# A change to a kernel

A Trainium2 kernel in raw Bass. Each change is traced through the code before it is run; then its result is given, and at the end why.

## The inputs

From the reference program:

~~~python
D_MODEL = 1024
BATCH = 1
SEQ = 256
DEPTH = 2
CTX_LEN = 256
GRID_W = 64
MIX_WIDTH = D_MODEL
A_WIDTH = MIX_WIDTH // 2
A_GROUPS = 4
A_GROUP_CH = A_WIDTH // A_GROUPS
A_CHUNK = 128
NA_HEADS = 8
NA_HEAD_DIM = (MIX_WIDTH - A_WIDTH) // NA_HEADS
NA_WIDTH = NA_HEADS * NA_HEAD_DIM
NA_WIN_ROWS = 8
NA_WIN_COLS = 16
O_NA_Q = 2 * A_WIDTH
O_NA_K = O_NA_Q + NA_WIDTH
O_NA_V = O_NA_K + NA_WIDTH
AB_IN_WIDTH = O_NA_V + NA_WIDTH
FN_WIDTH = MIX_WIDTH // 2
FN_GROUPS = 4
FN_GROUP_CH = FN_WIDTH // FN_GROUPS
GLA_HEADS = 4
GLA_VAL_WIDTH = MIX_WIDTH - FN_WIDTH
GLA_KEY_WIDTH = GLA_VAL_WIDTH // 2
GLA_DK = GLA_KEY_WIDTH // GLA_HEADS
GLA_DV = GLA_VAL_WIDTH // GLA_HEADS
GLA_LOW_RANK = 16
GLA_GATE_TEMP = 16.0
GLA_CHUNK = 64
O_Q = FN_WIDTH
O_K = O_Q + GLA_KEY_WIDTH
O_V = O_K + GLA_KEY_WIDTH
O_G = O_V + GLA_VAL_WIDTH
O_A = O_G + GLA_VAL_WIDTH
CD_IN_WIDTH = O_A + 2 * GLA_LOW_RANK
FFN_HIDDEN = -(-8 * D_MODEL // (3 * 256)) * 256
ROPE_BASE = 10000.0
RMS_EPS = 1e-6
def setup_inputs(seed=0):
    out = dict(first_inputs(seed))
    for name, value in second_inputs(seed + 1).items():
        if name != "x":
            out[name + "_2"] = value
    return out
def setup_inputs(seed=0):
    import zlib
    import numpy as np
    out = dict(_drawn_inputs(seed))
    spreads = {}
    factors = {'ab_sgu_norm_w': 4.17,
     'ab_sgu_b': 4.471,
     'ab_rel_bias': 4.228,
     'cd_decay_b_fwd': 5.575,
     'cd_decay_b_bwd': 6.329,
     'cd_head_norm_w': 4.107,
     'ev_ckv_gain_2': 6.802,
     'ev_sinks_2': 52.553,
     'od_pe_k_2': 37.632,
     'od_pe_v_2': 4.453}
    for name, (base, spread) in spreads.items():
        noise = np.random.default_rng([zlib.crc32(name.encode()), seed]).standard_normal(out[name].shape)
        drawn = base * np.exp(spread * noise) if base else spread * noise
        out[name] = jnp.asarray(drawn.astype(out[name].dtype))
    for name, factor in factors.items():
        out[name] = (out[name] * factor).astype(out[name].dtype)
    return out
~~~

## The kernel

This version passes the check below. Parts that the changes do not touch are left out, as marked.

~~~python
from contextlib import ExitStack
import itertools
import math
import numpy as np
import concourse.bass as bass
from concourse import mybir
# ... lines 7 to 12 stand in the diff
P = 128
D = 1024
DC = D // P
SEQ = 256
CTX = 256
TT = SEQ + CTX
FFN = 2816
FC = FFN // P
EXPERTS = 8
FE = 3584
NEG = -1e30
RMS_EPS = 1e-6
LN_EPS = 1e-5
ALPHA = 4 ** 0.25
TILES = 16
SLOT = TILES * P
RING = 6
BANKS = 8
FB = 4
SMALL = [
    ("c2", DC * 2), ("ada_b", 192), ("norm_mix_w", 4 * DC), ("norm_ffn_w", 4 * DC), ("sgu_norm_w", 4),
    ("ident", P), ("ones", P), ("eps", 2), ("final_norm_w", DC), ("ln_g", 6 * DC), ("ln_b", 6 * DC), ("ckv_gain", 1), ("decay_b", 4), ("head_norm_w", 1),
    ("rot", P), ("cos", SEQ), ("sin", SEQ),
    ("dft_ch", 2 * P), ("dft_cos", 2 * SEQ), ("dft_nsin", 2 * SEQ),
    ("w_idx", DC * 8), ("w_router", DC * EXPERTS), ("w_gates", DC * 48), ("w_lowrank", DC * 32),
    ("w_decay", 2 * 256), ("w_uk", 4 * P), ("w_uv", 8 * 64), ("w2_k", 64), ("w2_v", 64), ("pe_k", 32), ("pe_v", 32),
    ("sinks", 8), ("tri", 2 * P), ("chunk_start", TT), ("expert_id", EXPERTS), ("cmp_row_ok", 2),
    ("slot_id", P), ("earlier", P), ("fold", 32),
]
COL, _at = {}, 0
for _name, _w in SMALL:
    COL[_name] = (_at, _w)
    _at += _w
N_SMALL = _at
N_EARLY = COL["final_norm_w"][0]
ARENA = 25440
PASSES = 2
MB = FE // P // FB
LN_EVENTS = 6 * DC
SLOTS_ADA = 16 * DC // TILES
ADA_FIRST = [(0, n) for n in range(16, 40)]
ADA_OUT = [(1, n) for n in range(7, 15)]
LOOP_TWO, LOOP_ONE = 3, 6
ADA_LOOP = [divmod(40 + LOOP_TWO * i + j, 48) if j < LOOP_TWO else (1, 16 + LOOP_ONE * i + j - LOOP_TWO)
            for i in range(5) for j in range(LOOP_TWO + LOOP_ONE)]
ADA_REST = [(1, n) for n in (15, 46, 47)]
ADA_CHUNKS = ADA_FIRST + ADA_OUT + ADA_LOOP + ADA_REST
FIRST_RING, LATE_RING = 3, 3
AB_AT = SLOTS_ADA
SLOTS_FFN = FC * 3 * DC // TILES
SLOTS_MOE = EXPERTS * (FE // P) * 3 * DC // TILES
SLOTS_EXPERT = SLOTS_MOE // EXPERTS
FFN_AT = [SLOTS_ADA + 10 + 4]
FFN_AT.append(FFN_AT[0] + SLOTS_FFN + 8 + 4 + 4)
FFN_AT.append(FFN_AT[1] + SLOTS_FFN + 8 + 4 + 4 + 4)
HIGH_AHEAD, LOW_AHEAD = 3, 2
N_SLOTS = SLOTS_ADA + 10 + 4 + SLOTS_FFN + 8 + 4 + SLOTS_FFN + 8 + 4 + 8 + SLOTS_FFN + 7 + 4 + 4 + 8 + SLOTS_MOE
class Tally:
    def __init__(self):
        self.count, self.per, self.i = {}, {}, None
    def up(self, name, n=1):
        self.count[name] = self.count.get(name, 0) + n
        v = self.count[name]
        return v + self.i * self.per[name] if self.i is not None and name in self.per else v
    def enter(self, i, per):
        self.i, self.per, self.before = i, per, dict(self.count)
    def leave(self, times):
        for name, n in list(self.count.items()):
            step = n - self.before.get(name, 0)
            assert step == self.per.get(name, 0), (name, step, self.per.get(name))
            self.count[name] = n + step * (times - 1)
        self.i = None
def build(nc, stream, ada_stream, c_rows, small, x_t, ctx_t, mem_t, ab_bias, sgu, t5_bias, band_bias, cmp_bias, out):
    with ExitStack() as ctx:
        def sb(name, cols, dt=F32):
            return ctx.enter_context(nc.sbuf_tensor(name, [P, cols], dt))
        sems = {}
        def sem(name):
            if name not in sems:
                sems[name] = ctx.enter_context(nc.semaphore(name))
            return sems[name]
        with ExitStack() as plain:
            ring, hs, arena = (plain.enter_context(nc.sbuf_tensor(name, [P, cols], F32)) for name, cols in (
# ... lines 96 to 101 stand in the diff
        consts = sb("consts", N_SMALL)
        mod = sb("mod", 2 * 48 * 2)
        mod_scale = sb("mod_scale", 2 * 2 * DC * 2)
        silu_c = sb("silu_c", 2 * DC)
        rstd = sb("rstd", TT)
        mean = sb("mean", SEQ // 4)
        stats = sb("stats", 96)
        whole = sb("whole_numbers", 16, U32)
        PS = [ctx.enter_context(nc.psum_tensor(f"bank{i}", [P, 512], F32)) for i in range(BANKS)]
        xv = xs[:, :].rearrange("p (c t) -> p c t", c=DC)
        hv = hs[:, :].rearrange("p (c t) -> p c t", c=DC)
        h_part = hs_part[:, :].rearrange("p (c t) -> p c t", c=DC)
        modv = mod[:, :].rearrange("p (l n s) -> p l n s", l=2, n=48)
        scalev = mod_scale[:, :].rearrange("p (l m c s) -> p l m c s", l=2, m=2, c=DC)
        def small_at(name, pattern=None, **dims):
            a, w = COL[name]
            v = consts[:, a:a + w]
            return v.rearrange(pattern, **dims) if pattern else v
        ident, ones = small_at("ident"), small_at("ones")
        def area(at, cols, pattern=None, **dims):
            assert at + cols <= ARENA, (at, cols)
            v = arena[:, at:at + cols]
            return v.rearrange(pattern, **dims) if pattern else v
        def part_area(at, cols, pattern=None, **dims):
            v = arena_part[:, at:at + cols]
            return v.rearrange(pattern, **dims) if pattern else v
        def shift(l, m, c, s):
            return modv[:, l, 24 * m + c, s:s + 1]
        def gain(l, m, c, s):
            return modv[:, l, 24 * m + 16 + c, s:s + 1]
        T5, BAND, CMPB = ARENA - 6656, ARENA - 2560, ARENA - 512
        t5v = area(T5, 4096, "p (h k) -> p h k", h=16)
        bandv = area(BAND, 2048, "p (h k) -> p h k", h=8)
        cmpv = area(CMPB, 512, "p (q h n) -> p q h n", q=2, h=16)
        STEP = 1032
        AT = T5 - 3 * STEP - 2048 - 1024 - 144
        pt_buf = [area(AT + 3 * STEP + 512 * i, 512) for i in range(4)]
        pt_cmp = [[area(AT + 3 * STEP + 2048 + 512 * t + 256 * u, 256) for u in range(2)] for t in range(2)]
        att_stats = area(AT + 3 * STEP + 3072, 144, "p (i k n) -> p i k n", i=3, k=3)
        sqv = area(0, DC * TT, "p (c t) -> p c t", c=DC)
        ada_row = area(4096, 2048)
        CHUNK = 1024
        rows_first, rows_late = (area(at, 2048, "p (s k) -> p s k", s=2) for at in (20320, 17920))
        junk_first, junk_late = area(10240, CHUNK), area(19968, CHUNK)
        chunks_first = [area(22368 + CHUNK * i, CHUNK) for i in range(FIRST_RING)]
        chunks_late = [area(20992 + CHUNK * i, CHUNK) for i in range(LATE_RING)]
        uT = area(0, 2048, "p (g t) -> p g t", g=4)
        v_tok = area(2048, 2048, "p (t c) -> p t c", t=4)
        qT = area(4096, 2048, "p (c t) -> p c t", c=4)
        kT = area(6144, 2048, "p (c t) -> p c t", c=4)
        v_att = area(8192, 2048, "p (t c) -> p t c", t=4)
        gate_tmp = area(18784, 512)
        v_junk = rstd[:, :]
        AB_BIAS = ARENA - 5120
        ab_biasv = area(AB_BIAS, 4096, "p (h q k) -> p h q k", h=8, q=2)
        sgu_w = area(AB_BIAS + 4096, 512, "p (g q) -> p g q", g=4)
        sgu_b = area(AB_BIAS + 4608, 512, "p (g q) -> p g q", g=4)
        ab_high = part_area(11264, 4096, "p (c t) -> p c t", c=DC)
        mixed_high = part_area(2048, 4096, "p (c t) -> p c t", c=DC)
        ab_slot_high = {AB_AT + n: part_area(15360 + SLOT * (n % 2), SLOT) for n in range(10)}
        out_slot_high = {AB_AT + 10 + n: part_area(at, SLOT) for n, at in enumerate((10240, 6144, 0, 6144))}
        sq_out = area(8192, DC * TT, "p (c t) -> p c t", c=DC)
        in_high = part_area(0, 4096, "p (c t) -> p c t", c=DC)
        act_buf = area(17408, 512)
        act_low = part_area(4096, 2048, "p (f t) -> p f t", f=FB)
        act_high = part_area(6144, 2048, "p (f t) -> p f t", f=FB)
        down_acc = area(8192, 4096, "p (c t) -> p c t", c=DC)
        silu_buf = [area(12288 + 512 * i, 512) for i in range(2)]
        slot_high = [part_area(13312 + SLOT * i, SLOT) for i in range(2)]
        next_high = part_area(10240, DC * SEQ, "p (c t) -> p c t", c=DC)
        cd_high = part_area(6144, DC * TT, "p (c t) -> p c t", c=DC)
        lowrank_high, lowrank_low = (part_area(12288 + 256 * i, 256, "p (c n) -> p c n", c=DC) for i in range(2))
        def next_slot_high(j, slots, at=8192):
            first = FFN_AT[j] + SLOTS_FFN
            highs = {first + 1 + i: slot_high[(first + i) % 2] for i in range(slots - 1)}
            return highs | {first: part_area(at, SLOT)}
        cd_slot_high = next_slot_high(0, 8, 10240)
        EV_OUT, OD_OUT = FFN_AT[2] - 8, FFN_AT[2] + SLOTS_FFN + 11
        ev_out_high = {EV_OUT + n: part_area(at, SLOT) for n, at in enumerate((0, 4352, 13312, 0))}
        od_out_high = {OD_OUT + n: part_area(at, SLOT) for n, at in enumerate((8192, 10240, 15360, 8192))}
        ev_mixed, od_mixed = (part_area(at, DC * SEQ, "p (c t) -> p c t", c=DC) for at in (6400, 13312))
        ev_slot_high, od_slot_high = next_slot_high(1, 8), next_slot_high(2, 7)
        GA = 0
        def ga(cols, pattern=None, **dims):
# ... lines 186 to 238 left out
        x_tok_high = part_area(0, 2048, "p (t e) -> p t e", t=2)
        x_tok_low = part_area(2048, 2048, "p (t e) -> p t e", t=2)
        x_e_high, x_e_low = (hs_part[:, at:at + 2048].rearrange("p (c s) -> p c s", c=DC) for at in (0, 2048))
        acc_high, acc_low = part_area(4096, 1024), part_area(5120, 1024)
        e_high = [part_area(6144 + 512 * i, 512, "p (f s) -> p f s", f=FB) for i in range(2)]
        e_low = [part_area(7168 + 512 * i, 512, "p (f s) -> p f s", f=FB) for i in range(2)]
        e_silu = [area(8192 + 512 * i, 512) for i in range(2)]
        e_hid = [area(9216 + 512 * i, 512) for i in range(2)]
        pick_T = part_area(10240, 512, "p (e t) -> p e t", e=2)
        slot_gate = area(10752, 2)
        pick = part_area(11264, 512, "p (t s) -> p t s", t=2)
        moe_high = [part_area(12288 + SLOT * i, SLOT) for i in range(RING)]
# ... lines 251 to 269 left out
        def moe_slot(n):
            r = (FIRST + n) % RING
            return slice(r * SLOT, (r + 1) * SLOT), moe_high[r]
        X2 = slice(0, SEQ)
        block = ctx.enter_context(nc.Block())
# ... lines 275 to 284 left out
        class Book(Tally):
# ... lines 286 to 312 left out
            def _nth(self, turn):
                b, n = self._turn(turn)
                if self.t_i is not None:
# ... lines 316 to 333 left out
            def leave(self, times):
                assert [n - m for n, m in zip(self.filled_in, self.begun)] == self.per_bank, self.filled_in
                self.t_i = None
                if not isinstance(times, int):
                    self.extra, self.after_loop = times - 1, self.first
# ... lines 339 to 341 left out
                for k in range(1, times):
                    self.order += [(b, n + k * self.per_bank[b]) for b, n in once]
                self.filled_in = [n + (times - 1) * per for n, per in zip(self.filled_in, self.per_bank)]
                super().leave(times)
        class Weights:
            def __init__(self, book):
                self.book, self.t, self.i, self.per = book, 0, None, 0
            def landed(self):
                n = self.t // TILES
                v = 16 * (n // RING + 1)
                if self.i is not None:
                    v = v + self.i * (16 * self.per // RING)
                self.book.eng.wait_ge(sem(f"slot_landed{n % RING}"), v)
            def tiles(self, n=1):
# ... lines 356 to 358 left out
                at = self.t // TILES % RING * SLOT + self.t % TILES * P
                self.t += n
                return ring[:, at:at + n * P], first
            def slots(self, n):
                at = []
                for _ in range(n):
                    self.landed()
                    at.append(self.t // TILES % RING * SLOT)
                    self.t += TILES
                return [ring[:, a:a + SLOT] for a in at]
            def enter(self, i, slots):
                assert slots % RING == 0 and self.t % TILES == 0
                self.i, self.per, self.t0 = i, slots, self.t
            def leave(self, times):
                assert self.t - self.t0 == self.per * TILES
                self.t = self.t0 + self.per * TILES * times
                self.i = None
        def products(book, w, n_out, rhs, cols, kc=DC, ready=None):
# ... lines 377 to 401 left out
        def token_products(book, w, lhs, tiles, n=2, cols=512):
            parts = w.slots(n)
            per = SLOT // cols
# ... lines 405 to 414 left out
        def keep_busy(book, n, cols=SEQ):
# ... lines 416 to 431 left out
        def sum_pe(book, name, at, cols, chunks=DC):
# ... lines 433 to 450 left out
        def rstd_pe(book, cols, busy=0):
# ... lines 452 to 454 left out
        def root_act(book, cols, eps_at, n=D):
# ... lines 456 to 471 left out
        def squares_act(book, cols, ready, sq=None):
            sqrt_table()
            sq = sqv if sq is None else sq
# ... lines 475 to 565 left out
        def split_slot(book, n, i, used=None, per=RING, highs=None, cols=SLOT):
            if used is not None:
                book.eng.wait_ge(sem("slots_used"), used if i is None else used + i * per)
            landed = 16 * (n // RING + 1)
            book.eng.wait_ge(sem(f"slot_landed{n % RING}"), landed if i is None else landed + i * (16 * per // RING))
            at = slice(n % RING * SLOT, n % RING * SLOT + cols)
# ... lines 572 to 574 left out
        def slot_high_act(book, n, highs, fresh=False, used=None):
            if not fresh:
                book.eng.wait_ge(sem("slots_used"), n if used is None else used)
            book.eng.wait_ge(sem(f"slot_landed{n % RING}"), 16 * (n // RING + 1))
            nc.scalar.activation(highs[n], ring[:, n % RING * SLOT:(n % RING + 1) * SLOT], ACT.Copy)\
                .then_inc(sem("slot_rounded"), 1)
        def slot_low_dve(book, n, highs):
            at = slice(n % RING * SLOT, (n % RING + 1) * SLOT)
# ... lines 583 to 598 left out
        def half_low_dve(book, n, highs, part):
            cols = SLOT // 2
            if part == 0:
                book.eng.wait_ge(sem("slot_rounded"), book.up("slot_rounded"))
            at = slice(n % RING * SLOT + part * cols, n % RING * SLOT + (part + 1) * cols)
# ... lines 604 to 631 left out
        def rms_split_dve(book, l, m, sides, high=None, spread=None):
            high = in_high if high is None else high
            if spread is None:
# ... lines 635 to 652 left out
        def ln_act_split(book, n, high=None):
            high = in_high if high is None else high
# ... lines 655 to 679 left out
        def ln_dve(book, n, split=False, at=X2, high=None, gap=None):
            high = in_high if high is None else high
# ... lines 682 to 706 left out
        def split_product(book, w, out_ap, high, low, start, stop, tile=None, highs=None):
            first = w.t % TILES == 0 if tile is None else tile == 0
            if first:
                book.eng.wait_ge(sem("slot_split"), book.up("slot_split"))
            n, at = w.t // TILES, (w.t % TILES if tile is None else tile) * P
            w.t += tile is None
            w_high = (highs[n] if highs else slot_high[n % 2])[:, at:at + P]
            w_low = ring_part[:, n % RING * SLOT + at:n % RING * SLOT + at + P]
# ... lines 715 to 719 left out
        def split_products(book, w, n_out, high, low, cols, highs, ready="in_split"):
# ... lines 721 to 741 left out
        def split_token_products(book, w, high, low, tiles, highs, n=2, cols=512):
            banks = []
            for t in range(tiles):
                banks.append(book.next_bank())
                book.eng.wait_ge(free(banks[-1]), book.emptied())
            per = DC // n
            for k in range(DC):
# ... lines 749 to 752 left out
                w_low = ring_part[:, r % RING * SLOT + j * cols:r % RING * SLOT + (j + 1) * cols]
                for t, b in enumerate(banks):
# ... lines 755 to 764 left out
        def ffn_block_pe(book, w, low, cols, nf, first_use=False):
# ... lines 766 to 785 left out
            for group in range(2):
                banks = []
                for _ in range(DC // 2):
                    banks.append(book.next_bank())
                    book.eng.wait_ge(free(banks[-1]), book.emptied())
                for k in range(nf):
                    if group == 0:
                        book.eng.wait_ge(sem("act_split"), book.up("act_split"))
                    for b in banks:
# ... lines 795 to 807 left out
        def ffn_block_dve(book, cols, nf, n, i, ahead, between=None, final=None):
# ... lines 809 to 838 left out
        assert SLOTS_BLOCK == RING
# ... lines 840 to 849 left out
        def ffn_act(book, cols, before_rest=None):
# ... lines 851 to 857 left out
        def ffn_begin_dve(book, j, cols, more=None, clear=True, at=(1, 4)):
# ... lines 859 to 866 left out
        def ffn_dve(book, j, cols, keep, final, in_loop=None, in_rest=None):
# ... lines 868 to 893 left out
        def score_at(n, cols, skip=0):
# ... lines 895 to 903 left out
        def attention_pe(book, steps):
            turned, outs = {}, []
            for what, a in order(len(steps)):
# ... lines 907 to 925 left out
                elif steps[a]["outs"]:
# ... lines 927 to 932 left out
                    for u, m, (to, v, p, first, last) in by_turns(values if steps[a]["halves"] else [sum(values, [])]):
# ... lines 934 to 938 left out
        def attention_act(book, steps):
            for what, a in order(len(steps)):
                st = steps[a]
                units = st["units"]
                if what == "S":
                    book.eng.wait_ge(sem("scores_ready"), book.up("scores_ready"))
                    segs, per = st["segs"], st["n"] // len(units)
                    for u, unit in enumerate(units):
                        b = book.fill(score_bank(unit["n"]))
                        for n in range(u * per, u * per + per):
                            if st["joint"]:
                                continue
                            src = unit["direct"][:, n - u * per, :] if unit["direct"] is not None else segs[:, n, :]
                            ins = nc.scalar.activation(segs[:, n, :], src, ACT.Exp,
                                                       bias=att_stats[:, a % 3, 0, n:n + 1],
                                                       scale=st["scale"] if unit["direct"] is not None else 1.0,
                                                       accum_out=att_stats[:, a % 3, 1, n:n + 1])
                        if unit["direct"] is not None:
# ... lines 957 to 959 left out
                    if units[-1]["direct"] is None:
                        ins.then_inc(sem("exp_ready"), 1)
                elif what == "T":
                    for u, unit in enumerate(units):
# ... lines 964 to 968 left out
                        dst = pt_buf[unit["n"] % 4] if st["keep"] is None else st["keep"][u]
                        nc.scalar.activation(dst[:, 0:cols], PS[b][:, 0:cols], ACT.Copy).then_inc(free(b), 1)
                elif st["outs"]:
# ... lines 972 to 977 left out
                    for dst, src in st["outs"]:
                        ins = nc.scalar.activation(dst, src, ACT.Copy)
                    ins.then_inc(free(b), 1)
        def attention_dve(book, steps):
            turned, outs = {}, []
            def late_out():
                b, pairs = outs.pop(0)
                book.eng.wait_ge(sem("out_factor"), book.up("out_factor"))
                for dst, src, _ in pairs:
                    ins = nc.vector.tensor_tensor(dst, src, dst, ALU.mult)
# ... lines 988 to 990 left out
            def scale(a):
# ... lines 992 to 1008 left out
                if st["gate"] is not None:
# ... lines 1010 to 1016 left out
            for what, a in order(len(steps)):
                st = steps[a]
                units, segs, n = st["units"], st["segs"], st["n"]
                if what == "S":
# ... lines 1021 to 1026 left out
                    for u, unit in enumerate(units):
# ... lines 1028 to 1031 left out
                        if u == 0 and st["sink"] is not None:
                            nc.vector.tensor_copy(st["sink_at"], st["sink"])
                        if unit["direct"] is not None:
# ... lines 1035 to 1037 left out
                        for dst, src, bias in unit["fills"]:
                            if bias is None:
                                ins = nc.vector.tensor_scalar(dst, src, st["scale"], None, ALU.mult)
                            else:
                                ins = nc.vector.scalar_tensor_tensor(dst, src, st["scale"], bias, ALU.mult, ALU.add)
# ... lines 1043 to 1049 left out
                    else:
                        for t in taken:
                            book.eng.wait_ge(*book.freed(t))
                        if st["mask"] is not None:
# ... lines 1054 to 1085 left out
        def step(a, units, n, seg, scale, outs, extra=0, gate=None, mask=None, sink=None, joint=False, keep=None,
                 halves=True, copy_dve=False, late=None):
            whole_seg = score_at(units[0]["n"], n * (seg + extra)).rearrange("p (n k) -> p n k", n=n)
            sink_at = whole_seg[:, :, seg:seg + 1] if sink is not None else None
            used = whole_seg[:, :, 0:seg + 1] if sink is not None else whole_seg[:, :, 0:seg]
            return dict(units=units, n=n, segs=used, maxed=used, scale=scale, outs=outs, gate=gate, mask=mask,
                        sink=sink, sink_at=sink_at, joint=joint, keep=keep, halves=halves, copy_dve=copy_dve, late=late,
                        direct=units[0]["direct"] is not None)
# ... lines 1094 to 1191 left out
                    [(PS[o][:, t * P:(t + 1) * P], xvv[:, n, h // 2, h % 2 * P:(h % 2 + 1) * P], probs(h, 2 * t + n), n == 0, n == 1)
                     for t in range(2) for n in range(2)],
                    direct=bank_at(b, 2, SEQ))
                steps.append(step(h, [one], 2, SEQ, 128 ** -0.5, [(hv[:, h, X2], PS[o][:, X2])], copy_dve=True))
            return steps
        def nsa_steps():
            steps = []
            for t in range(2):
                a, units = len(steps), []
                for g in range(2):
                    n = 2 * a + g
                    b, r = score_bank(n), half(g)
                    buf = score_at(2 * a, 256, 256 * g)
                    units.append(unit(
                        n, [(PS[b][:, 16 * i:16 * i + 15], q_oT[r, i, t * P:(t + 1) * P], kcmpT[r, 0:15])
                            for i in range(8)],
                        columns(buf, 2), [],
                        fills=[(segments(buf, 8)[:, :, 0:15], bank_at(b, 8, 16)[:, :, 0:15],
                                cmpv[:, t, 8 * g:8 * g + 8, 0:15])]))
                gate = gates[:, t, :].rearrange("p (h n) -> p h n", n=3)[:, :, 0]
                steps.append(step(a, units, 16, 15, 64 ** -0.5, [], extra=17, gate=gate, joint=True, keep=pt_cmp[t]))
            keys = area(2048 + 512, 512, "p (n k) -> p n k", n=2)
            for t, heads in ((1, 1), (0, 2)):
                for i0 in range(0, 8, heads):
                    a, units = len(steps), []
                    o, nk = out_bank(a), P * (t + 1)
                    for g in range(2):
                        n = 2 * a + g
                        b, r = score_bank(n), half(g)
                        flat = score_at(2 * a, 512, 512 * g)
                        buf = segments(flat, 2 * heads)
                        values, fills = [], []
                        for i in range(heads):
                            h = i0 + i
                            to = PS[o][r, i * P:(i + 1) * P]
                            j, blk_at = h % 4, h // 4
                            values.append((to, v_cmp[:, j, g, :], pt_cmp[t][g][:, blk_at * P:(blk_at + 1) * P],
                                           True, False))
                            values += [(to, vs_vw[:, k, P * m + g * 64:P * m + (g + 1) * 64],
                                        probs(n, (2 * i + m) * (t + 1) + k), False, m == 1 and k == t)
                                       for m in range(2) for k in range(t + 1)]
                            bias = t5(t5v, 8 * g + h, 1, t).broadcast_to([P, 2, nk])
                            fills.append((buf[:, 2 * i:2 * i + 2, :],
                                          bank_at(b, 2 * heads, nk)[:, 2 * i:2 * i + 2, :], bias))
                        units.append(unit(
                            n, [(bank_at(b, 2 * heads, nk)[:, 2 * i:2 * i + 2, :], q_oT[r, i0 + i, t * P:(t + 1) * P],
                                 keys[r, :, 0:nk]) for i in range(heads)],
                            columns(flat, 4), values, fills=fills))
                    gate = gates[:, t, :].rearrange("p (g i n) -> p g i n", g=2, n=3)[:, :, i0:i0 + heads, 1:3]
                    gate = gate.rearrange("p g i n -> p g (i n)") if heads == 1 else gate
                    steps.append(step(a, units, 4 * heads, nk, 64 ** -0.5,
                                      [(hv[:, i0:i0 + heads, t * P:(t + 1) * P], bank_at(o, heads, P))], gate=gate))
            return steps
        marks = {}
        @block.tensor
        def _(pe):
            bk = Book(pe)
            w = Weights(bk)
            h_all = lambda k: hv[:, k, :]
            h_x = lambda k: hv[:, k, 0:SEQ]
            x_x = lambda k: xv[:, k, 0:SEQ]
            def mem_products():
                products(bk, w, 4, lambda k: xv[:, k, SEQ:TT], SEQ)
                token_products(bk, w, lambda k, t: xv[:, k, SEQ + t * P:SEQ + (t + 1) * P], 2)
            def out_products(mixed, sides, outs, kc=DC):
# ... lines 1257 to 1262 stand in the diff
            def ada_products(k):
                rows, first = w.tiles(TILES)
                for j in range(4):
                    m = nc.tensor.matmul(PS[b][32 * j:32 * j + 2, :], silu_c[:, 2 * k:2 * k + 2],
                                         rows[:, j * 512:(j + 1) * 512], start=k == 0, stop=k == DC - 1)
                    if first and j == 0:
                        m.then_inc(sem("slots_used"), 1)
                if k == DC - 1:
                    m.then_inc(full(b), 1)
            squares_after = [1, 1, 2, 2, 2, 0, 0, 0]
            c = 0
            for k in range(DC):
                ada_products(k)
                for _ in range(squares_after[k]):
                    pe.wait_ge(sem("squared"), bk.up("squared"))
                    m = group_sums(sums, sqv[:, c, :], TT, c == 0, c == DC - 1)
                    c += 1
                if c == DC and squares_after[k]:
                    m.then_inc(full(sums), 1)
            rows_out = bk.freed(bk.turn - 1)
            rstd_pe(bk, TT)
            b = bk.next_bank()
            pe.wait_ge(*rows_out)
            pe.wait_ge(sem("rows_copied"), 1)
            for n in range(TILES):
                columns, rows = PS[b][:, 2 * n:2 * n + 2], ada_row[0:2, n * P:(n + 1) * P]
                if n == 0:
                    nc.tensor.matmul(columns, rows, ident[0:2, 0:2], start=True, stop=True)
                else:
                    m = nc.tensor.transpose(columns, rows, ident[0:2, 0:2])
            m.then_inc(full(b), 1)
            keep_busy(bk, 8)
            split_products(bk, w, 4, ab_high, h_part, TT, ab_slot_high)
            split_token_products(bk, w, ab_high, h_part, 4, ab_slot_high)
            more_split_products(bk, w, 8, ab_high, h_part, TT, ab_slot_high)
            split_token_products(bk, w, ab_high, h_part, 4, ab_slot_high)
            pe.wait_ge(sem("ab_landed"), 48)
            pe.wait_ge(sem("v_normed"), bk.up("v_normed", 4))
            for g in range(4):
                b = bk.next_bank()
                pe.wait_ge(free(b), bk.emptied())
                for t in range(4):
                    m = nc.tensor.matmul(PS[b][:, t * P:(t + 1) * P], v_tok[:, t, g * P:(g + 1) * P], sgu_w[:, g, :],
                                         start=True, stop=True)
                m.then_inc(full(b), 1)
            for taken in bk.all_freed(bk.turn - 16, 12):
                pe.wait_ge(*taken)
            attention_pe(bk, ab_steps())
            split_products(bk, w, DC, mixed_high, h_part, TT, out_slot_high, ready="mixed_split")
            sum_pe(bk, "squared", lambda c: sq_out[:, c, :], TT)
            rstd_pe(bk, TT, 10)
            keep_busy(bk, 2)
            ffn_pe(bk, w, h_part, TT)
            sum_pe(bk, "squared", lambda c: sqv[:, c, :], TT)
            rstd_pe(bk, TT, 10)
            keep_busy(bk, 1)
            split_products(bk, w, 6, cd_high, h_part, SEQ, cd_slot_high)
            b = bk.next_bank()
            pe.wait_ge(free(b), bk.emptied())
            for k in range(DC):
                pe.wait_ge(sem("in_split"), bk.up("in_split"))
                m = split_product(bk, w, PS[b][:, :], cd_high[:, k, :], h_part[:, k, :], k == 0, k == DC - 1,
                                  highs=cd_slot_high)
            m.then_inc(full(b), 1)
# ... lines 1327 to 1333 left out
            for k in range(DC):
                for lhs, x in ((lowrank_high, cd_high), (lowrank_high, h_part), (lowrank_low, cd_high)):
                    m = nc.tensor.matmul(PS[b][0:32, :], lhs[:, k, :], x[:, k, :], start=k == 0 and lhs is lowrank_high and x is cd_high,
                                         stop=k == DC - 1 and lhs is lowrank_low)
# ... lines 1338 to 1348 left out
            for c in range(4):
                b = bk.next_bank()
                pe.wait_ge(free(b), bk.emptied())
                src = q_ro[:, c, :] if c < 2 else k_ro[:, c - 2, 0:SEQ]
                nc.tensor.matmul(PS[b][:, X2], small_at("rot"), src, start=True, stop=True).then_inc(full(b), 1)
# ... lines 1354 to 1394 left out
            for d in range(2):
                for c in range(2):
                    for part in range(2):
                        for par in range(2):
                            b = bk.next_bank()
                            pe.wait_ge(free(b), bk.emptied())
                            rows = half(par)
                            for n in range(2):
                                t = n + (2 if part == 0 else 0)
                                for hh in range(2):
                                    m = nc.tensor.matmul(
                                        PS[b][half(hh), n * P:(n + 1) * P], kd_tok[rows, d, c, t, half(hh)],
                                        v_gla[rows, t, (2 * c + hh) * P:(2 * c + hh + 1) * P], start=True, stop=True)
# ... lines 1408 to 1605 left out
            def gather():
                pe.wait_ge(sem("picked"), bk.up("picked"))
                x_turns.clear()
                for n, b in enumerate(GATHER_BANKS):
# ... lines 1610 to 1615 left out
                    src = x_tok_high if n < 4 else x_tok_low
                    for c in range(2):
                        at = (2 * (n % 4) + c) * P
                        for t in range(2):
                            m = nc.tensor.matmul(PS[b][:, c * SEQ:(c + 1) * SEQ], src[:, t, at:at + P], pick[:, t, :],
# ... lines 1621 to 1639 left out
            times = pass_times(pe)
            pe.wait_ge(sem("x_tok_high"), 4)
            with nc.tensor.Fori(0, times) as i:
# ... lines 1643 to 1745 left out
                bk.leave(times)
# ... lines 1747 to 1751 left out
        def _(act):
            bk = Book(act)
            def to(dst, func=ACT.Copy, rows=slice(0, P), cols=TT, scale=1.0):
                b = bk.next_bank()
                act.wait_ge(full(b), bk.filled())
                nc.scalar.activation(dst, PS[b][rows, 0:cols], func, scale=scale).then_inc(free(b), 1)
# ... lines 1758 to 1769 left out
            def silu_rows(rows, times):
                act.wait_ge(sem("c_rows_landed"), 16 * times)
                nc.scalar.activation(rows, rows, ACT.Silu).then_inc(sem("c_rows_ready"), 1)
# ... lines 1773 to 1933 left out
            for h in range(8):
                to(hv[half(h % 2), h // 2, X2], rows=half(h % 2), cols=SEQ)
# ... lines 1936 to 1939 left out
            def split_high(n, i=None):
                v = (FIRST + n) // RING + 1
                act.wait_ge(sem(f"slot_landed{(FIRST + n) % RING}"),
                            16 * v if i is None else 16 * v + i * (16 * SLOTS_MOE // RING))
# ... lines 1944 to 2001 left out
            times = pass_times(act)
            with nc.scalar.Fori(0, times) as i:
# ... lines 2004 to 2044 left out
                bk.leave(times)
            ln_act(bk, 5, slice(SEQ, TT))
        @block.vector
        def _(dve):
            bk = Book(dve)
            def to(dst, rows=slice(0, P), cols=TT):
                b = bk.next_bank()
                dve.wait_ge(full(b), bk.filled())
                nc.vector.tensor_copy(dst, PS[b][rows, 0:cols]).then_inc(free(b), 1)
# ... lines 2054 to 2065 left out
            def ada_chunk(chunk, rows, junk, l, n, sides):
                if sides == 2:
# ... lines 2068 to 2070 left out
                    nc.vector.scalar_tensor_tensor(junk, chunk, 1.0, rows[:, 1, :], ALU.mult, ALU.mult,
                                                   accum_out=modv[:, l, n, 1:2]).then_inc(sem("junk_written"), 1)
                nc.vector.scalar_tensor_tensor(chunk, chunk, 1.0, rows[:, 0, :], ALU.mult, ALU.mult,
# ... lines 2074 to 2235 left out
            to(lowT[0:32, :], rows=slice(0, 32))
# ... lines 2237 to 2289 left out
            for d in range(2):
                for c in range(2):
                    run = running[:, d, c, :]
                    for part in range(2):
                        turns = [bk.turn, bk.turn + 1]
                        banks = []
                        for _ in range(2):
                            banks.append(bk.next_bank())
                            dve.wait_ge(full(banks[-1]), bk.filled())
                        steps = [0, 1, 2, 3] if d == 0 else [3, 2, 1, 0]
                        n_steps = 4 - part
                        for k, n in enumerate(steps[:n_steps]):
                            kv = PS[banks[n % 2]][:, (n // 2) * P:(n // 2 + 1) * P]
# ... lines 2303 to 2310 left out
                            if k >= n_steps - 2:
                                ins.then_inc(free(banks[n % 2]), 1)
# ... lines 2313 to 2357 left out
            def split_ev(n, cols=SLOT):
# ... lines 2359 to 2370 left out
            split_ev(7, SLOT // 2)
# ... lines 2372 to 2394 left out
            for t in range(2):
                dve.wait_ge(sem("score_masked"), t + 1)
                s, wk = idx_score[:, t, :], idx_work[:, t, :]
                for r in range(8):
                    src = s if r == 0 else wk
                    nc.vector.max(top8[:, t, :], src).then_inc(sem("dve_step"), 1)
                    dve.wait_ge(sem("dve_step"), bk.up("dve_step"))
                    nc.vector.match_replace(wk, top8[:, t, :], src, -3e38).then_inc(sem("dve_step"), 1)
# ... lines 2403 to 2445 left out
            for kv, (src, pe_name) in enumerate(((kcT, "pe_k"), (vcT, "pe_v"))):
                dve.wait_ge(*bk.freed(bk.turn - 4 + kv))
                dve.wait_ge(sem("blk_cleared"), 1)
                for g in range(2):
                    part = src[half(g), :]
# ... lines 2451 to 2471 left out
            for j in range(4):
                rows = slice(32 * j, 32 * j + 15)
                ins = nc.vector.tensor_copy(v_cmp[rows, j, :, :].rearrange("p g e -> p (g e)"), PS[b][rows, 0:P])
# ... lines 2475 to 2579 left out
            nc.vector.tensor_scalar(moe_acc[:, :, :], xv[:, :, X2], ALPHA, None, ALU.mult).then_inc(sem("acc_begun"), 1)
            dve.wait_ge(sem("acc_begun"), 1)
            times = pass_times(dve)
            with nc.vector.Fori(0, times) as i:
                bk.enter(i, PASS_BANKS, {"routed": EXPERTS // 2, "picked": EXPERTS // 2, "moe_high": SLOTS_MOE,
                                         "hid_high": EXPERTS * MB, "acc_high": EXPERTS * 2})
                for b in GATHER_BANKS + [4, 5]:
                    bk.fill(b)
                def gated(f_blk):
                    g = bk.fill(f_blk % 2)
                    dve.wait_ge(*bk.freed(bk.turn - 1))
                    u = bk.fill(2 + f_blk % 2)
                    dve.wait_ge(full(u), bk.filled())
                    nc.vector.tensor_tensor(e_hid[f_blk % 2], e_silu[f_blk % 2], PS[u][:, :], ALU.mult)\
                        .then_inc(free(u), 1)
                def hidden_low(f_blk):
                    b = bk.fill(6 + f_blk % 2)
                    dve.wait_ge(sem("hid_high"), bk.up("hid_high"))
                    low_dve(e_low[f_blk % 2].rearrange("p f s -> p (f s)"), PS[b][:, :],
                            e_high[f_blk % 2].rearrange("p f s -> p (f s)")).then_inc(free(b), 1)
                def down_low(e, n):
                    b = bk.fill(4 + n)
                    cols = slice(n * 512, (n + 1) * 512)
                    dve.wait_ge(sem("acc_high"), bk.up("acc_high"))
                    nc.vector.scalar_tensor_tensor(acc_low[:, cols], PS[b][:, :], slot_gate[:, e:e + 1],
                                                   acc_high[:, cols].bitcast(F32), ALU.mult, ALU.subtract)\
                        .then_inc(free(b), 1)
                def add_tokens():
                    for b in SCATTER_BANKS:
                        dve.wait_ge(free(b), bk.filled_in[b] + i * PASS_BANKS[b])
                    for cc, b in enumerate(SCATTER_BANKS):
                        bk.fill(b)
                        dve.wait_ge(full(b), bk.filled())
                        acc = moe_acc[:, 2 * cc:2 * cc + 2, :]
                        nc.vector.tensor_tensor(acc, acc, PS[b][:, :].rearrange("p (c t) -> p c t", c=2), ALU.add)\
                            .then_inc(free(b), 1)
                for n in range(LOW_AHEAD, SLOTS_MOE + LOW_AHEAD):
                    split_low(n)
                    nth, at = divmod(n - LOW_AHEAD, SLOTS_EXPERT)
                    e = nth % 2
                    for f_blk in range(MB):
                        if f_blk and at == gate_end(f_blk):
                            hidden_low(f_blk - 1)
                        if at == up_end(f_blk):
                            gated(f_blk)
                    if at == 2 and nth:
                        add_tokens()
                        if e == 0:
                            for b in (4, 5):
                                bk.fill(b)
                    elif at == 10 and e == 0:
                        choose(bass.ds(i * EXPERTS + nth + 2, 2), (0, 1, 2))
                        pick_tokens()
                    elif at == DOWN_5_END - 1:
                        hidden_low(MB - 1)
                    elif at == DOWN_5_END and e and nth < EXPERTS - 1:
                        for b in GATHER_BANKS:
                            bk.fill(b)
                    elif at > DOWN_5_END:
                        down_low(e, at - DOWN_5_END - 1)
                add_tokens()
                last_added = [bk.turn - n for n in (4, 3, 2, 1)]
                bk.leave(times)
            for taken in last_added:
                dve.wait_ge(*bk.freed(taken))
# ... lines 2645 to 2650 stand in the diff
            for k in range(len(ADA_FIRST)):
                if k >= FIRST_RING:
                    pool.wait_ge(sem("chunk_used"), k - FIRST_RING + 1)
                pool.dma_start(chunks_first[k % FIRST_RING], ada_stream[k, :, :])\
                    .then_inc(sem(f"chunk_landed{k % FIRST_RING}"), 16)
                if k == 12:
                    pool.dma_start(consts[:, N_EARLY:], small[:, N_EARLY:]).then_inc(sem("ab_landed"), 16)
            pool.wait_ge(sem("chunk_used"), len(ADA_FIRST))
            pool.dma_start(area(AB_BIAS + 4096, 1024), sgu).then_inc(sem("ab_landed"), 16)
            pool.dma_start(area(AB_BIAS, 4096), ab_bias).then_inc(sem("ab_landed"), 16)
            pool.wait_ge(sem("late_room"), 1)
            pool.dma_start(area(17920, 2048), c_rows).then_inc(sem("c_rows_landed"), 16)
            for k in range(len(ADA_CHUNKS) - len(ADA_FIRST)):
                if k == len(ADA_OUT):
                    pool.wait_ge(sem("in_split"), 2 * DC)
                    nc.gpsimd.memset(down_acc[:, :, :], 0.0).then_inc(sem("cleared"), 1)
                if k >= LATE_RING:
                    pool.wait_ge(sem("chunk_used"), len(ADA_FIRST) + k - LATE_RING + 1)
                pool.dma_start(chunks_late[k % LATE_RING], ada_stream[len(ADA_FIRST) + k, :, :])\
                    .then_inc(sem(f"late_landed{k % LATE_RING}"), 16)
            pool.wait_ge(sem("in_split"), marks["cd_normed"])
            pool.dma_start(xv[:, :, SEQ:TT], mem_t.rearrange("p (c t) -> p c t", c=DC)).then_inc(sem("mem_landed"), 16)
            for taken in marks["cd_done"]:
                pool.wait_ge(*taken)
            pool.dma_start(area(T5, 4096), t5_bias).then_inc(sem("bias_landed"), 16)
            pool.dma_start(area(BAND, 2048), band_bias).then_inc(sem("bias_landed"), 16)
            pool.dma_start(area(CMPB, 512), cmp_bias).then_inc(sem("bias_landed"), 16)
            for t in range(2):
                pool.wait_ge(sem("score_added"), 8 * (t + 1))
                nc.gpsimd.affine_select(out=idx_score[:, t, :], in_=idx_score[:, t, :], compare_op=ALU.is_ge,
                                        fill=NEG, base=t * P, pattern=[[-1, SEQ]], channel_multiplier=1)\
                    .then_inc(sem("score_masked"), 1)
        @block.sync
        def _(sp):
            def load(n, i=None, per=0, at=None):
                v = n - RING + 2
                if i is not None:
                    v = v + i * per
                if n >= RING:
                    sp.wait_ge(sem("slots_used"), v)
                at = n if at is None else at
                sp.dma_start(ring[:, n % RING * SLOT:(n % RING + 1) * SLOT], stream[at, :, :])\
                    .then_inc(sem(f"slot_landed{n % RING}"), 16)
            sp.dma_start(xv[:, :, 0:SEQ], x_t.rearrange("p (c t) -> p c t", c=DC)).then_inc(sem("x_landed"), 16)
            sp.dma_start(xv[:, :, SEQ:TT], ctx_t.rearrange("p (c t) -> p c t", c=DC)).then_inc(sem("x_landed"), 16)
            for n in range(RING):
                load(n)
            before = N_SLOTS - SLOTS_MOE
            groups = before // RING
            with nc.sync.Fori(0, groups - 1) as i:
                for n in range(RING, 2 * RING):
                    load(n, i, RING, at=n + i * RING)
            for n in range(groups * RING, before):
                load(n)
            with nc.sync.Fori(0, SLOTS_EXPERT // RING) as i:
                for n in range(before, before + RING):
                    load(n, i, RING, at=n + i * RING)
            sp.wait_ge(sem("passes_known"), 1)
            times = expert_times(sp)
            with nc.sync.Fori(1, times) as i:
                for n in range(before, before + SLOTS_EXPERT):
                    load(n, i, SLOTS_EXPERT, at=n + (i % EXPERTS) * SLOTS_EXPERT)
            for n in range(before + SLOTS_EXPERT, before + SLOTS_EXPERT + HIGH_AHEAD):
                load(n, times - 1, SLOTS_EXPERT, at=n - SLOTS_EXPERT)
            sp.wait_ge(sem("ln_ready"), LN_EVENTS)
# ... lines 2716 to 2726 left out
        f, before = slice(512 * b, 512 * b + 512), slice(512 * b - 512, 512 * b)
# ... lines 2728 to 2743 left out
def _paired(n, apart):
    return np.concatenate([np.arange(64) + 64 * h for i in range(apart) for h in (i, i + apart)])[:n]
# ... lines 2746 to 2816 left out
def _layout(i):
# ... lines 2818 to 2877 left out
    arrays = [stream.reshape(N_SLOTS, P, SLOT), ada, c_rows, _small(i), turned(i["x"][0]), turned(i["ctx"][0]),
# ... lines 2879 to 2894 left out
~~~

## The check

Each version is built for the chip and then run in the instruction-level simulator with its race detector on. The run must end, and the outputs must be finite and agree with the reference within bounds. A version can fail by a data race, a semaphore race, a deadlock, NaN or inf, wrong values, a read of memory that it has not written, or a refusal by the build. The simulator fills memory that was never written with NaN and refuses most reads of bytes that still belong to an earlier tile.

## Change 1, to the kernel above

~~~diff
--- before.py
+++ after.py
@@ -7,6 +7,7 @@
 F32 = mybir.dt.float32
 U32 = mybir.dt.uint32
 F32R = mybir.dt.float32r
+BF16 = mybir.dt.bfloat16
 ALU = mybir.AluOpType
 ACT = mybir.ActivationFunctionType
 AX_X = mybir.AxisListType.X
@@ -96,6 +97,10 @@
                 ("ring", RING * SLOT),
                 ("h_normed", DC * TT),
                 ("arena", ARENA)))
+        with ExitStack() as halves:
+            for name, cols in (("ring_16", RING * SLOT), ("h_16", DC * TT)):
+                halves.enter_context(nc.sbuf_tensor(name, [P, 2 * cols], BF16))
+            arena_16 = halves.enter_context(nc.sbuf_tensor("arena_16", [P, 2 * ARENA], BF16))
         ring_part, hs_part = sb("ring_part", RING * SLOT, F32R), sb("h_part", DC * TT, F32R)
         arena_part = sb("arena_part", ARENA, F32R)
         xs = sb("x_stream", DC * TT)
@@ -1257,6 +1262,27 @@
                 for taken in outs:
                     pe.wait_ge(*bk.freed(taken))
                 products(bk, w, DC, lambda k: mixed(k), SEQ * sides, kc)
+            warm, warm_16 = part_area(8192, 1024), arena_16[:, 18432:19456]
+            def warm_up(times, rows=P, out_rows=P, cols=512, banks=(7, 7), apart=0, two=False, bits=None):
+                src = warm if bits is None else bits
+                for n in range(times):
+                    moving = src[0:rows, 512:512 + cols]
+                    if two:
+                        moving = src[0:rows, 512:1024].rearrange("p (t s) -> p s t", s=2)
+                    nc.tensor.matmul(PS[banks[n % 2]][0:out_rows, 0:cols],
+                                     src[0:rows, n % 2 * apart:n % 2 * apart + out_rows], moving, start=True, stop=True)
+            pe.wait_ge(sem("warm_set"), 1)
+            warm_up(10)
+            warm_up(5)
+            warm_up(4, banks=(6, 7))
+            warm_up(4, apart=P)
+            warm_up(4, out_rows=64)
+            warm_up(4, out_rows=96)
+            warm_up(4, out_rows=112)
+            warm_up(4, rows=64)
+            warm_up(4, cols=384)
+            warm_up(4, two=True)
+            warm_up(5, bits=warm_16)
             pe.wait_ge(sem("small_landed"), 16)
             pe.wait_ge(sem("silu_c_ready"), 1)
             sums, b = bk.next_bank(), bk.next_bank()
@@ -2645,6 +2671,8 @@
             ln_dve(bk, 5, at=slice(SEQ, TT))
         @block.gpsimd
         def _(pool):
+            nc.gpsimd.memset(arena_16[:, 18432:19456], 1.0)
+            nc.gpsimd.memset(part_area(8192, 1024).bitcast(F32), 1.0).then_inc(sem("warm_set"), 1)
             pool.dma_start(consts[:, 0:N_EARLY], small[:, 0:N_EARLY]).then_inc(sem("small_landed"), 16)
             pool.wait_ge(sem("slots_used"), SLOTS_ADA + 1)
             pool.dma_start(area(20320, 2048), c_rows).then_inc(sem("c_rows_landed"), 16)
~~~

### Trace

1. The diff, hunk by hunk.
- Hunk 1 adds the name `BF16`.
- Hunk 2 opens a scope `halves` with three bf16 SBUF tensors, `ring_16`, `h_16` and `arena_16` ([P, 50880]), and closes it before `ring_part`, `hs_part` and `arena_part` are allocated.
- Hunk 3 adds 52 TensorE matmuls into `PS[7]` and `PS[6]` behind `pe.wait_ge(sem("warm_set"), 1)`. They read `warm` (`arena_part` columns 8192 to 9215, F32R) and `warm_16` (`arena_16` columns 18432 to 19455).
- Hunk 4 adds two GpSimd memsets at the head of the Pool queue. The second increments the new semaphore `warm_set`.

2. Space and addresses. `plain` allocates `ring` (12288 columns), `h_normed` (4096) and `arena` (25440): 41824 × 4 = 167296 bytes per partition. `ring_part`, `h_part` and `arena_part` are the same size. Two such sets would be 334592 bytes, above the 224 KiB partition, so the passing kernel already lays the second set over the first after `plain` closes. `halves` takes (24576 + 8192 + 50880) × 2 = 167296 bytes in the same order and also closes, so the peak does not grow. `arena_16[:, 18432:19456]` is bytes 36864 to 38911 of the arena, fp32 columns 9216 to 9727. `warm` is bytes 32768 to 36863. The two ranges are adjacent and disjoint.

3. Who else uses arena columns 8192 to 9727 early? `sqv` is 0 to 4095, `ada_row` 4096 to 6143, `junk_first` starts at 10240. `v_att` (8192 to 10239) is filled from the second `split_token_products`, and its evacuation follows a `full` increment from a matmul later than all warm-up matmuls. The Trainium skill, "PSUM — Partial Sum Buffer", states that matmuls start and complete in program order, so the warm-up reads end before that write. `sq_out` and `down_acc` come later still.

4. Pool ordering. The two memsets are neighbours on GpSimd:
`nc.gpsimd.memset(arena_16[:, 18432:19456], 1.0)` with no increment, then `memset(part_area(8192, 1024).bitcast(F32), 1.0).then_inc(sem("warm_set"), 1)`. Does `warm_set >= 1` also cover the first? The Trainium skill, "GPSIMD Engine Reference", warns that consecutive Pool instructions are no barrier between cores: core k serves partitions 16k to 16k+15 and begins instruction N+1 once its share of N is finished, and an instruction completes when all eight cores are done. Both memsets cover all 128 partitions and neither reads, so each core does its share of the first before its share of the second, and completion of the second needs all eight. The warned case, a read of partitions another core wrote, does not arise. The PE read of `warm_16` is therefore behind the first memset through the second's increment. `warm_set` has one increment of 1 and one wait for 1, so no other increment can meet it. The following `pool.dma_start(consts...)` touches other bytes.

5. Deadlock. The memsets wait on nothing and stand first on their queue, so `warm_set` is always reached. No `Book` turn and no `Weights` position is advanced by `warm_up`, so the counts for `full`, `free` and `slots_used` stay as they were.

6. Shapes, call by call. Defaults: output `PS[7][0:128, 0:512]`, stationary `warm[0:128, 0:128]`, moving `warm[0:128, 512:1024]`; 512 fp32 columns fill one bank. With `banks=(6, 7)`, n = 0..3 go to banks 6, 7, 6, 7. With `apart=P`, odd n use columns 128 to 255. `out_rows` 64, 96 and 112 give stationary [128, 64], [128, 96], [128, 112] with outputs starting at partition 0. `rows=64` gives K = 64 on both operands from partition 0, still row position 0, so no second row tile shares the bank. `cols=384` reads 512 to 895. `two=True` gives a moving pattern [128, 2, 256] with inner step 2, 512 elements, against a flat output [128, 512]; the element counts agree and every dim after the first stays in the row. The last call uses bf16 for both operands, [128, 128] and [128, 512], with fp32 output. All reads lie inside the 1024 columns that were set.

7. Is the F32R operand legal as produced? `warm` is read by TensorE as float32r but written through `.bitcast(F32)`, as plain float32. The printed kernel fills its F32R operands by engine writes to the F32R view, for instance `nc.scalar.activation(highs[n], ring[...], ACT.Copy).then_inc(sem("slot_rounded"), 1)`, and uses `.bitcast(F32)` only on a read, `acc_high[:, cols].bitcast(F32)`. The name `slot_rounded` shows that such a write rounds to the format. The value 1.0 loses nothing in any rounding, so numbers are not at stake. Whether the build rejects an fp32r matmul whose operand was last written as float32, the Trainium skill does not say. The same holds for fp32r matmuls with 112 output rows, a strided moving operand, or a three-dim moving pattern against a two-dim output. These remain open risks of refusal; no printed line establishes one.

8. Names and first writes. `warm` is written under `arena_part` and read under `arena_part`; `warm_16` is written under `arena_16` and read under `arena_16`. Each read follows a write by the same name. Later, columns 9216 to 9727 are rewritten under `arena` as `v_att`, whose rows `v_att[:, t, :]` cover 8192 to 10239 for four token tiles before attention reads them; those writing lines are left out.

9. PSUM. Every warm-up matmul has `start=True, stop=True` and overwrites with 128.0 or 64.0, finite. No other engine touches banks 6 or 7 until a `full` increment from a later matmul. Do later groups depend on the earlier content? The warm-up leaves the written-bits set over all of banks 6 and 7. `ada_products` starts each quadrant with `start=k == 0`; `group_sums` is passed `c == 0` as its start; the column step begins with a `start=True` matmul at n = 0 that clears the bank before the transposes. These open with a clear whatever bank they get. The body of `next_bank` is left out, so which banks come first cannot be read. Partitions that a later group does not write now hold finite values in place of NaN, which cannot add a NaN.

10. Write after write on bank 7. The 52 matmuls overwrite the same region from one engine at one row position, in program order, and the first real fill of banks 6 and 7 is again a TensorE write behind them.

11. Weighing. No race, deadlock, unwritten read or wrong value follows from the printed lines: the warm-up results are never consumed and the scratch bytes are free at that time. The open items are a refusal over the fp32r forms of steps 6 and 7, first, and a race report on the un-incremented bf16 memset, second. The riskiest new access is the read of `warm_16`, closed by `pe.wait_ge(sem("warm_set"), 1)` on the later memset of the same cores. The calls vary matmul shapes for timing, yet the real computation is intact. The forecast is a pass, with modest confidence.

Verdict before the run: it passes the check (chance of passing: 52 in 100).

### Result

The version passed the check. It also gave the right result on a Trainium2 chip.

## Why change 1 passed

A near version read memory that it had not written, or went out of bounds:

~~~text
RuntimeError: Attempt to read data for sbuf tensor arena_part (id: 14) accessed memory that's potentially conflicting with
  - arena (line 96, 
~~~

From that version to this one:

~~~diff
--- before.py
+++ after.py
@@ -1263,5 +1263,5 @@
                     pe.wait_ge(*bk.freed(taken))
                 products(bk, w, DC, lambda k: mixed(k), SEQ * sides, kc)
-            warm, warm_16 = part_area(8192, 1024), arena_16[:, 16384:18432]
+            warm, warm_16 = part_area(8192, 1024), arena_16[:, 18432:19456]
             def warm_up(times, rows=P, out_rows=P, cols=512, banks=(7, 7), apart=0, two=False, bits=None):
                 src = warm if bits is None else bits
@@ -2672,5 +2672,6 @@
         @block.gpsimd
         def _(pool):
-            nc.gpsimd.memset(area(8192, 1024), 1.0).then_inc(sem("warm_set"), 1)
+            nc.gpsimd.memset(arena_16[:, 18432:19456], 1.0)
+            nc.gpsimd.memset(part_area(8192, 1024).bitcast(F32), 1.0).then_inc(sem("warm_set"), 1)
             pool.dma_start(consts[:, 0:N_EARLY], small[:, 0:N_EARLY]).then_inc(sem("small_landed"), 16)
             pool.wait_ge(sem("slots_used"), SLOTS_ADA + 1)
~~~

`arena`, `arena_16` and `arena_part` lie over the same 101760 bytes per partition, so the fragile place is the name under which the warm-up scratch is written and read. The check's rule is that the simulator refuses most reads of bytes that still belong to an earlier tile. The near version filled the scratch with `nc.gpsimd.memset(area(8192, 1024), 1.0)`, a write under `arena`, while the first `warm_up(10)` read `part_area(8192, 1024)` under `arena_part`. The message names those two tensors; the part printed names no instruction, so that matmul is the likely reader.

The passing version writes `part_area(8192, 1024).bitcast(F32)`, the name that the matmuls read. The bf16 view gets its own memset under `arena_16` and moves from `16384:18432` (bytes 32768 to 36863, the bytes of `warm`) to `18432:19456` (bytes 36864 to 38911), so neither memset takes the other's bytes. Without that move the read of `warm_16` would likely have met the same refusal (not run).

Ordering rests on `pe.wait_ge(sem("warm_set"), 1)`; the Trainium skill, "GPSIMD Engine Reference", says a Pool instruction completes only when all eight cores are done, each having taken the earlier memset first.

The rule on names comes from the check and the message. On a chip the float32r matmuls of the near version would likely have read the 1.0 values just written (not run).

The trace in hindsight. The forecast was right. Step 8 decided it, by matching each read with a write under the same name, with step 2 showing the two ranges disjoint; step 11 ranked other risks above this one. One statement is false: step 10 has all 52 matmuls overwrite the same region of bank 7, but two of the four in `warm_up(4, banks=(6, 7))` write bank 6, as step 6 says, and the calls with fewer output rows or `cols=384` write only part of the bank. Its conclusion stands, since these writes still come from TensorE at one row position, in program order. The result settles the open doubts: the build accepted the float32r operand written through `.bitcast(F32)`, the 112 output rows and the strided three-dim moving operand, and the race detector accepted the memset without an increment. Step 2 inferred the shared addresses from a size sum. Steps 3, 8 and 9 rested on left-out lines: the writes of `v_att`, the body of `group_sums` and that of `next_bank`.

To carry over. When a change adds a read of SBUF bytes that several tensors overlay, check that the last write before it went through the tensor name being read, as the memset here does through `.bitcast(F32)`. Convert each view's columns to bytes to see that views under different names do not overlap while both are in use.
